# A change to a kernel

A Trainium2 kernel in raw Bass. Each change is traced through the code before it is run; then its result is given, and at the end why.

## The inputs

From the reference program:

~~~python
D_MODEL = 1024
BATCH = 1
SEQ = 512
DEPTH = 1
MEM_LEN = 256
ROPE_THETA = 500000.0
EPS = 1e-6
NEG = -1e30
Q_BLOCK = 128
N_BRANCH = 3
BRANCH_WIDTH = 512
A_HEADS = 8
A_HEAD_DIM = 64
A_ROT = A_HEAD_DIM // 4
IDX_HEADS = 8
IDX_DIM = 64
IDX_ROT = IDX_DIM // 4
TOPK_MAX = 256
B_HEADS = 8
B_NOPE = 64
B_ROPE = 32
B_VDIM = 64
B_QK = B_NOPE + B_ROPE
B_Q_RANK = 384
B_KV_RANK = 256
M_HEADS = 4
M_HEAD_DIM = 128
SPLITS = (
    A_HEADS * A_HEAD_DIM,
    A_HEADS * A_HEAD_DIM,
    A_HEADS * A_HEAD_DIM,
    IDX_HEADS * IDX_DIM,
    IDX_DIM,
    IDX_HEADS,
    BRANCH_WIDTH,
    B_Q_RANK,
    B_KV_RANK,
    B_ROPE,
    BRANCH_WIDTH,
    M_HEADS * M_HEAD_DIM,
    BRANCH_WIDTH,
    N_BRANCH * D_MODEL,
)
D_IN = (4 * A_HEADS * A_HEAD_DIM + IDX_DIM + IDX_HEADS + BRANCH_WIDTH
        + B_Q_RANK + B_KV_RANK + B_ROPE + BRANCH_WIDTH
        + M_HEADS * M_HEAD_DIM + BRANCH_WIDTH + N_BRANCH * D_MODEL)
POOL_WINDOWS = (2, 4, 8, 16)
N_HEADS = 16
def setup_inputs(seed=0):
    out = dict(first_inputs(seed))
    for name, value in second_inputs(seed + 1).items():
        if name != "x":
            out[name + "_2"] = value
    return out
def setup_inputs(seed=0):
    import zlib
    import numpy as np
    out = dict(_drawn_inputs(seed))
    spreads = {}
    factors = {'g_norm': 8.0,
     'g_qn_a': 8.0,
     'g_kn_a': 8.0,
     'g_cq': 8.0,
     'g_ckv': 8.0,
     'g_qn_b': 8.0,
     'g_kn_b': 8.0,
     'g_mem': 8.0,
     'g_qn_m': 8.0,
     'g_kn_m': 8.0,
     'pe_k_2': 64.0,
     'pe_v_2': 30.28,
     'norm_mix_2': 8.0,
     'w_in_2': 5.917,
     'w_pool_2': 6.052,
     'pool_scale_2': 8.0,
     'w_ck1_2': 8.0,
     'w_ck2_2': 8.0,
     'w_cv1_2': 8.0,
     'w_cv2_2': 8.0,
     'w_proj_pool_2': 6.054,
     'w_proj_nsa_2': 8.0,
     'w_out_2': 5.795,
     'norm_mlp_2': 64.0,
     'w_ff1_2': 8.0,
     'w_ff2_2': 8.0}
    for name, (base, spread) in spreads.items():
        noise = np.random.default_rng([zlib.crc32(name.encode()), seed]).standard_normal(out[name].shape)
        drawn = base * np.exp(spread * noise) if base else spread * noise
        out[name] = __import__('jax').numpy.asarray(drawn.astype(out[name].dtype))
    for name, factor in factors.items():
        out[name] = (out[name] * factor).astype(out[name].dtype)
    return out
~~~

## The kernel

This version passes the check below. Parts that the changes do not touch are left out, as marked.

~~~python
from contextlib import ExitStack
import numpy as np
import concourse.bass as bass
from concourse import mybir
ALU = mybir.AluOpType
ACT = mybir.ActivationFunctionType
AX = mybir.AxisListType
F32 = mybir.dt.float32
F32R = mybir.dt.float32r
I32 = mybir.dt.int32
P = 128
S = 512
TT = S // P
D = 1024
KT = D // P
NEG = -1e30
TAKEN = -3e38
BIG = 3e38
EPS = 1e-6
TOPK = 128
TWO_PI = 2 * np.pi
ROUND = 1.5 * 2.0 ** 23
PI_LOW = 3.1415925
QA, KA, VA, QI, KI, WI, ZA, CQ, CKV, KR, ZB, QM, ZM, GATES = (
    0, 512, 1024, 1536, 2048, 2112, 2120, 2632, 3016, 3272, 3304, 3816, 4328, 4840)
IN1_W = GATES // 10
KVB, QB, KB, YTA, YTB, YTM = 0, 1024, 1792, 2760, ZB, ZM
GATED, MERGED, XRES = 512, 1536, 3816
U2, Q2, KC2, VC2, KS2, VS2, KW2, VW2, GN2, GATES2 = (
    0, 512, 1536, 1664, 1792, 1920, 2048, 2176, 2304, 2352)
IN2_W = GATES2 // 6
W1C = 2352
POOLC, WPOOLC = 3376, 3648
GATED2 = 512
NCMP = 31
HEADS = 8
# ... lines 37 to 44 stand in the diff
CMP_SHIFT, CMP_EXP, CMP_SUM, CMP_NORM, CMP_T = (3, 24), (4, 25), (5, 26), (6, 27), (8, 40)
SCORE_BANKS = (0, 1, 6, 7)
PAIR_GATE0, PAIR_UQ, PAIR_UKV, PAIR_GATE1, PAIR_MERGE, PAIR_OUT1, PAIR_IN2, PAIR_M2, PAIR_OUT2, PAIR_FF = (
    48, 52, 54, 58, 54, 90, 98, 122, 150, 158)
RING = 4
IN1_AT, IN1_COL, MEM_AT = (0, 1, 2, 3, 4, 5, 8, 9, 10, 11), (3, 4, 0, 1, 2, 5, 6, 7, 8, 9), (6, 7)
STRIP_GATE0, STRIP_UQ, STRIP_UKV, STRIP_GATE1, STRIP_MERGE, STRIP_OUT1, STRIP_IN2, STRIP_M2, STRIP_OUT2, STRIP_FF = (
    12, 13, 14, 17, 16, 28, 30, 36, 44, 46)
STRIPS = ("A" * 12 + "D" + "AAAA" + "D" + "DD" + "DDDD" * 2 + "DD" + "A" * 6 + "D" * 8 + "DD"
          + "D" + "DDD" * 7 + "DD")
PAIRS_OF = [4] * 13 + [2, 1, 2, 1] + [4] + [2, 2] + [4, 4, 2, 2] * 2 + [4] * 8 + [4, 4, 2, 2, 4, 4, 4, 4] + [4, 4] + [4] + [4, 2, 2] * 7 + [2, 2]
GROUPS = {}
GROUP_OF = []
for _name, _n, _who in (
        ("vec", 1, "A"), ("vec2", 1, "A"), ("mem", 4, "AD"), ("iq", 4, "AD"), ("ik", 1, "AD"), ("r1", 1, "A"),
        ("aq", 4, "A"), ("ak", 4, "A"), ("cq", 3, "AD"), ("ckv", 2, "AD"),
        ("b0", 8, "A"), ("b1", 8, ("A", "D")), ("mq", 4, "A"), ("mk", 2, "A"),
        ("ck", 1, "D"), ("cv", 1, "D"), ("rb", 1, "A"),
        ("ckh", 1, "D"), ("cvh", 1, "D"), ("ckt", 1, "A"), ("cvt", 1, "A"),
        ("kcmp", 1, "D"), ("vcmp", 1, "D"), ("pd", 4, "A"), ("kct", 1, "A"), ("py", 4, "A"),
        ("n0", 6, "AD"), ("n1", 6, "AD"), ("end", 0, "")):
    GROUPS[_name] = len(GROUP_OF)
    GROUP_OF += [_who] * _n if isinstance(_who, str) else list(_who) * (_n // 2)
LOW_GROUPS = ("iq", "ik", "r1", "cq", "ckv", "rb", "ckt", "cvt", "kcmp", "vcmp", "py", "n0")
def group_bank(name, n):
    return (2 if name in LOW_GROUPS else 6) + (GROUPS[name] + n) % 2
def strip_banks(s):
    first = 4 * ((s + (s <= STRIP_GATE1)) % 2)
    return slice(first, first + 4)
def groups_emptied(who, through):
    return sum(who in g for g in GROUP_OF[:through + 1])
def strip_end(s):
    return sum(PAIRS_OF[:s + 1])
def strips_emptied(who, through):
    return sum(who == g for g in STRIPS[:through + 1])
def at(i, count):
    if isinstance(i, int):
        return count(i)
    step = count(2) - count(1)
    return i * step + (count(1) - step)
def wait(eng, sem, value):
    if not isinstance(value, int) or value > 0:
        eng.wait_ge(sem, value)
def constants():
    p = np.arange(P)
    out = {"ident": np.eye(P)}
    causal = np.zeros((P, S))
    causal[:, S - P:] = np.where(p[None, :] <= p[:, None], 0.0, NEG)
    out["causal"] = causal
    inva = 500000.0 ** (-np.arange(0, 16, 2) / 16)
    invb = 500000.0 ** (-np.arange(0, 32, 2) / 32)
    out["inv"] = np.tile(np.concatenate([inva, invb])[None], (P, 1))
    pos = (np.arange(TT)[None, :] * P + p[:, None]).astype(np.float64)
    inv2 = 10000.0 ** (-np.arange(0, 64, 2) / 64)
    ang = (pos[:, :, None].astype(np.float32) * inv2.astype(np.float32)).astype(np.float64)
    out["cos2"], out["sin2"] = np.cos(ang).reshape(P, -1), np.sin(ang).reshape(P, -1)
    end = p * 16 + 31
    angc = (end[:, None].astype(np.float32) * inv2.astype(np.float32)).astype(np.float64)
    out["cosc"], out["sinc"] = np.cos(angc), np.sin(angc)
    end = np.arange(NCMP) * 16 + 31
    cmask = np.full((P, TT, 32), NEG)
    cmask[:, :, :NCMP] = np.where(end[None, None, :] <= pos[:, :, None], 0.0, NEG)
    out["cmask"] = cmask.reshape(P, -1)
    out["anyc"] = (pos >= 31).astype(np.float64)
    first, rest, halo = (np.zeros((P, 4, n)) for n in (P, P, 16))
    for g, w in enumerate(WINDOWS):
        for t in range(P):
            lo = max(0, t - w + 1)
            first[lo:t + 1, g, t] += 1.0 / min(t + 1, w)
            rest[lo:t + 1, g, t] += 1.0 / w
            first[t, g, t] -= 1.0
# ... lines 116 to 121 left out
def two_block_kernel(
# ... lines 123 to 126 left out
    with ExitStack() as ctx:
# ... lines 128 to 231 left out
        sums = place("sums", [P, 8])
        rsum = place("rsum", [P, 8])
# ... lines 234 to 237 left out
        probs_c = proj[:, :, POOLC:POOLC + 256]
# ... lines 239 to 246 left out
        bank = [ctx.enter_context(nc.psum_tensor(f"bank{i}", [P, 512], F32)) for i in range(8)]
        VEC = dict(norm=0, mem=8, qb=16, kb=17, qa=18, ka=19, qm=20, km=21,
                   mix=22, mlp=30, pool=38, cq=42, ckv=45, pek=47, pev=63)
        names = (
# ... lines 251 to 257 left out
            "scores", "masked", "exps", "rsums", "normed", "probs_t", "copied_a", "copied_d", "applied", "o_emptied",
            "cmp_scores", "cmp_evicted", "cmp_turned", "cmp_taken", "cmp_shifted", "cmp_exp", "cmp_rsum", "cmp_normed", "cmp_t", "cmp_copied_a", "cmp_copied_d",
# ... lines 260 to 262 left out
        sem = {n: ctx.enter_context(nc.semaphore(n)) for n in names}
        landed = [ctx.enter_context(nc.semaphore(f"landed{i}")) for i in range(RING)]
        UNITS, PASSES = [], []
        STAGE_UNITS, STAGE_PASSES = {}, {}
        def add_pass(stage, units, **empty):
            STAGE_UNITS.setdefault(stage, [len(UNITS), 0])
            STAGE_PASSES.setdefault(stage, [len(PASSES), 0])
            for j, u in enumerate(units):
                UNITS.append(dict(dict(start=True, stop=True, gate=None, k_lo=None), **u,
                                  pas=len(PASSES), first=j == 0, last=j == len(units) - 1))
            PASSES.append(dict(last=len(UNITS) - 1, **empty))
            STAGE_UNITS[stage][1] = len(UNITS)
# ... lines 275 to 288 left out
        for pair in range(HEADS // 2):
            add_pass("a", [unit(h, i, q=q_t[half_rows(h), pair, i * P:(i + 1) * P],
                                k=k_t[half_rows(h), pair, 0:(i + 1) * P], mask=allow_mask(i), n=(i + 1) * P,
                                v=[proj[:, t, VA + 64 * h:VA + 64 * h + 64] for t in range(i + 1)], scale=64 ** -0.5)
                           for i in LARGE_SMALL for h in (2 * pair, 2 * pair + 1)],
# ... lines 294 to 306 left out
        def nsa_unit(g, pair, i, kind, odd):
            h = 2 * pair + odd
            u = dict(q=queries2[g][h][:, i * P:(i + 1) * P], scale=64 ** -0.5, start=i == LARGE_SMALL[0] and kind == 1, stop=kind == 2,
# ... lines 310 to 315 left out
        for g in range(2):
            for pair in range(HEADS // 2):
                add_pass("n", [nsa_unit(g, pair, i, kind, odd)
                               for large, small in (LARGE_SMALL[0:2], LARGE_SMALL[2:4])
                               for kind in (1, 2) for i in (large, small) for odd in range(2)],
                         z=None, y=proj[:, pair, Q2 + S * g:Q2 + S * g + S])
        def sc_slots(stage):
            if stage == "a":
                more = [proj[:, t, QA:QA + S] for t in range(4)]
            elif stage == "n":
# ... lines 326 to 329 left out
        def prob_slots(stage):
# ... lines 331 to 333 left out
            elif stage == "n":
# ... lines 335 to 341 left out
        ORDER["n"].insert(ORDER["n"].index(p_n + CMP_KEYS), "keys")
        ORDER["n"].insert(ORDER["n"].index(p_n + CMP_ROWS), "rows")
        def entry(stage, pos):
            order = ORDER[stage]
            return order[pos] if 0 <= pos < len(order) else None
        def is_step(e):
            return e is not None and e not in ("keys", "rows")
        def applied_at(stage, pos):
            if stage not in TOGETHER:
# ... lines 351 to 353 left out
            return [p for p in (entry(stage, q) for q in both) if is_step(p)]
        def turns_first(stage, pos):
            return stage in TOGETHER and pos % 2 == 0
# ... lines 357 to 367 left out
        def _(sp):
# ... lines 369 to 449 left out
            for j in range(6):
                c = (j + 3) % 6 * IN2_W
                for q in range(4):
# ... lines 453 to 459 left out
                    elif j == 2:
                        sp.dma_start(w1v[:, 4 * q:4 * q + 4, :],
                                     w_cv1_2[0, S * q:S * q + S, :].rearrange("(l p) c -> p l c", p=P)).then_inc(sem["w1v_in"], 16)
                    elif j == 3 and q == 0:
                        for k, w in enumerate((w_ck2_2, w_cv2_2)):
                            sp.dma_start(wc2[:, k], w[0].rearrange("(j p) c -> p j c", p=P)).then_inc(sem["wc2_in"], 16)
                    elif j == 3 and q == 1:
                        sp.dma_start(proj[:, 0:4, POOLC:POOLC + 272], pool_d).then_inc(sem["pool_in"], 16)
                    elif j == 3 and q == 2:
                        sp.dma_start(proj[:, 0:4, WPOOLC:WPOOLC + P], w_pool_2[0].rearrange("g c d -> c g d"))\
                          .then_inc(sem["wpool_in"], 16)
                    elif j == 4:
# ... lines 472 to 479 left out
            sp.wait_ge(sem["applied"], len(UNITS))
# ... lines 481 to 506 left out
        def _(pool):
# ... lines 508 to 530 left out
            def attention(stage):
                slots, SC = sc_slots(stage), SC_OF[stage]
                u0 = STAGE_UNITS[stage][0]
                for u in range(*STAGE_UNITS[stage]):
                    w = UNITS[u]
                    if stage == "n" and u - u0 in (2 * CMP_NORM[0], 2 * CMP_NORM[1]):
                        g = CMP_NORM.index((u - u0) // 2)
# ... lines 538 to 543 left out
                    v = slots[u % SC][:, 0:w["n"]]
                    pool.wait_ge(sem["rsums"], u // 2 + 1)
                    gate = 1.0 if w["gate"] is None else w["gate"]
                    pool.tensor_scalar(v, v, rsum[:, u % SC:u % SC + 1], gate, ALU.mult, ALU.mult)\
                        .then_inc(sem["normed"], 1)
# ... lines 549 to 593 left out
        def _(pe):
# ... lines 595 to 598 left out
            def group(name, n, work):
# ... lines 600 to 604 left out
                work(bank[group_bank(name, n)]).then_inc(sem["group_done"], 1)
            def enter_strips(name, passes):
# ... lines 607 to 609 left out
                wait(pe, sem["o_emptied"], passes)
# ... lines 611 to 629 left out
            def strip_products(s, p0, tiles, halves, kt0, x_parts, width, feature_major, first=True, last=True,
                               tok=TT, before=None):
                x_hi, x_lo = x_parts
                for q in range(tiles):
# ... lines 634 to 637 left out
                    for kk in range(n_half):
# ... lines 639 to 643 left out
                        for b in range(tok):
                            dst = bank[strip_banks(s)][b]
# ... lines 646 to 672 left out
            def turn_x(r, k):
# ... lines 674 to 677 left out
                transposes([(proj[:, t, XRES + P * k:XRES + P * k + P], P, P) for t in range(TT)])(bank[k if r else k % 4])\
# ... lines 679 to 685 left out
            def raw_parts(r):
                def before(kt):
# ... lines 688 to 697 left out
                    if r == 2 and kt == 7:
                        pe.wait_ge(sem["r_spread"], 2)
                        transposes([(r_cols[:, t, :], P, P) for t in range(TT)])(bank[4]).then_inc(sem["r_turned"], 1)
                return before
            def scores(u, b):
                w = UNITS[u]
                o = bank[b][:, 0:w["k"].shape[-1]]
# ... lines 705 to 708 left out
            def step_scores(stage, pos):
                p, banks = entry(stage, pos), score_banks(stage, pos)
# ... lines 711 to 744 left out
            def index_scores(part):
                def before(kt):
                    if kt == 2:
                        strip_left(2 + part)
                    if kt >= 2:
                        for n in (12 * part + 2 * kt - 4, 12 * part + 2 * kt - 3):
# ... lines 751 to 753 left out
                            o, q = bank[4 * (1 - part) + n % 4][:, 0:(i + 1) * P], q_parts[:, h, i * P:(i + 1) * P]
# ... lines 755 to 757 left out
            def turn_z(n, first):
                pe.wait_ge(sem["z_ready"], n + 1)
                wait(pe, sem["zt_emptied"], 4 * n)
                c = (ZA, ZB, ZM)[n]
                for k in range(4):
                    transposes([(proj[:, t, c + P * k:c + P * k + P], P, P) for t in range(TT)])(bank[first + k])\
# ... lines 764 to 816 left out
            def turn(u, src):
                n_all = UNITS[u]["n"]
                for t in range(-(-n_all // P)):
                    n = min(P, n_all - t * P)
                    ins = pe.transpose(bank[2 + u % 2][0:n, t * P:(t + 1) * P], src[:, t * P:t * P + n], ident)
                ins.then_inc(sem["probs_t"], 1)
            def apply_tile(u, t, src):
                w = UNITS[u]
                nt = len(w["v"])
                n = min(P, w["n"] - t * P)
                ins = pe.matmul(bank[4 + w["pas"] % 2][w["rows"], w["cols"]], w["v"][t], src[0:n, t * P:(t + 1) * P],
# ... lines 828 to 830 left out
            def compressed_keys(g, banks):
                for quad in range(2):
                    for j in range(4):
                        ins = pe.matmul(bank[banks[quad]][32 * j:32 * j + 32, :], kc_t[:, g, :],
                                        queries2[g][4 * quad + j].bitcast(F32), start=True, stop=True, skip_group_check=True)
                    ins.then_inc(sem["cmp_scores"], 1)
            def compressed_rows(g, banks):
                for quad in range(2):
                    pe.wait_ge(sem["cmp_evicted"], 2 * g + quad + 1)
                    transposes([(cmp_rows[:, quad, i * P:i * P + P], P, P) for i in range(TT)])(bank[banks[quad]])\
                        .then_inc(sem["cmp_turned"], 1)
            def turn_compressed(g, quad, first_pass):
# ... lines 843 to 845 left out
                else:
                    pe.wait_ge(sem["cmp_copied_a"], g + 1)
                for i in range(TT):
                    ins = pe.transpose(bank[4 + (first_pass + 1) % 2][:, i * P:(i + 1) * P],
                                       proj[:, i, KC2 + P * quad:KC2 + P * quad + P], ident)
                ins.then_inc(sem["cmp_t"], 1)
            def apply_compressed(g, k, pas):
                pe.wait_ge(sem["cmp_copied_a"], g + 1)
                pe.wait_ge(sem["cmp_copied_d"], g + 1)
                quad, half_ = k // 2, k % 2
                pe.matmul(bank[4 + pas % 2][:], v_c[:, 2 * g + half_, :], probs_c[:, :, P * quad:P * quad + P],
                          start=False, stop=False, skip_group_check=True)
            def turn_step(stage, pos):
                p, sc_of, SC = entry(stage, pos), sc_slots(stage), SC_OF[stage]
                if is_step(p):
                    wait_copied(pe, 2 * p - 2)
                    wait_copied(pe, 2 * p - 1)
                    for u in (2 * p, 2 * p + 1):
                        pe.wait_ge(sem["normed"], u + 1)
                        turn(u, sc_of[u % SC])
            def attention(stage):
                p0, p1 = pairs_in(stage)
                prob_of = prob_slots(stage)
                LAG_T = LAG_T_OF[stage]
                LAG_PV = LAG_T + 1
                nsa = stage == "n"
                entrance = {"a": (STRIP_GATE0, 3, 4, 1), "b0": (STRIP_GATE1, 2, 3, 2),
                            "n": (STRIP_M2 + 3, 3, 4, 3)}.get(stage, (0, -1, -1, 0))
                for pos in range(len(ORDER[stage]) + LAG_PV):
                    e, two_back = entry(stage, pos), entry(stage, pos - 2)
# ... lines 876 to 879 left out
                    if turns_first(stage, pos):
                        turn_step(stage, pos - LAG_T)
                    if e is not None and pos >= AHEAD[stage]:
                        if two_back == "keys":
                            pe.wait_ge(sem["cmp_evicted"], 4)
                        elif two_back == "rows":
                            pe.wait_ge(sem["cmp_taken"], 4)
                        elif two_back is not None:
                            wait(pe, sem["masked"], 2 * two_back + 2)
                        if e == "keys":
                            compressed_keys(1, score_banks(stage, pos))
                        elif e == "rows":
# ... lines 892 to 894 left out
                    if nsa and is_step(e):
                        for g in range(2):
                            if e - p0 - CMP_T[g] in (0, 1):
                                turn_compressed(g, e - p0 - CMP_T[g], UNITS[2 * p0]["pas"] + 4 * g)
                    if not turns_first(stage, pos):
                        turn_step(stage, pos - LAG_T)
                    for p in applied_at(stage, pos - LAG_PV):
# ... lines 902 to 904 left out
                        w = UNITS[one]
                        if w["first"] and w["pas"] >= 2:
                            pe.wait_ge(sem["o_emptied"], w["pas"] - 1)
                        p_one, p_two = prob_of[one % len(prob_of)], prob_of[two % len(prob_of)]
                        if nsa and UNITS[two]["last"]:
                            apply_compressed((p - p0) // PER_GROUP, (p - p0) // 8 % 4, w["pas"])
                        if w["rows"] != UNITS[two]["rows"]:
# ... lines 912 to 914 left out
                        else:
                            for t in range(len(w["v"])):
                                apply_tile(one, t, p_one)
                            for t in range(len(UNITS[two]["v"])):
# ... lines 919 to 1118 left out
            def last_strip(buf, s, p0):
# ... lines 1120 to 1123 left out
                for t in range(TT):
                    c = slice(t * P, t * P + P)
                    for kt in range(4):
                        slot = (p0 + kt // 2) % RING
                        wh, wl = w_hi[:, slot, kt % 2, :], w_lo[:, slot, kt % 2, :]
                        for j, (lhs, rhs) in enumerate(((h_hi[:, kt, c], wh), (h_hi[:, kt, c], wl), (h_lo[:, kt, c], wh))):
                            ins = pe.matmul(bank[4 * (s % 2) + t][:], lhs, rhs, start=kt == 0 and j == 0,
# ... lines 1131 to 1151 left out
        def _(act):
# ... lines 1153 to 1155 left out
            def part_hi(p, slot, halves, width):
                act.wait_ge(landed[slot], p // RING * 16 + 16 if isinstance(p, int) else (p + (RING - slot)) * 4)
                act.activation(w_hi[:, slot, 0:halves, 0:width], raw[:, slot, 0:halves, 0:width], ACT.Copy)\
# ... lines 1159 to 1165 left out
            def group_wait(name, n):
                act.wait_ge(sem["group_done"], GROUPS[name] + n + 1)
                return bank[group_bank(name, n)]
            def strip_wait(i, s):
                act.wait_ge(sem["pair_used"], at(i, lambda j: strip_end(s(j))))
                sx = s(i if isinstance(i, int) else 1)
                return bank[strip_banks(sx)]
            def turned_hi(r, k, v, pair=None):
# ... lines 1174 to 1176 left out
                act.mul(xt_hi[:, k, :], bank[k if r else k % 4][:], vec[:, v + k:v + k + 1]).then_inc(sem["xt_hi"], 1)
            def row_squares(t, src, c, before):
                wait(act, sem["squares"], before)
# ... lines 1180 to 1200 left out
            def queries_hi(name, k, parts):
                b = group_wait(name, k)
                act.activation(parts[2 * k][0:64], b[0:64, :], ACT.Copy)
                act.activation(parts[2 * k + 1][64:128], b[64:128, :], ACT.Copy).then_inc(sem["group_a"], 1)
            def keys_hi(name, k, r, parts):
                b = group_wait(name, k)
                act.activation(parts[0][0:64], b[r, :], ACT.Copy)
                act.activation(parts[0][64:128], b[r, :], ACT.Copy).then_inc(sem["group_a"], 1)
            def index_relu(n0):
                for n in range(n0, n0 + 4):
# ... lines 1211 to 1214 left out
                    act.activation(sc[:, n % 4, 0:w], bank[(4 if n < 12 else 0) + n % 4][:, 0:w], ACT.Relu, scale=64 ** -0.5)\
# ... lines 1216 to 1220 left out
            def turned_z(n, c, first):
                act.wait_ge(sem["zt_done"], 4 * n + 4)
                for k in range(4):
                    act.mul(proj[:, k, c:c + S], bank[first + k][:], 0.5).then_inc(sem["zt_emptied"], 1)
# ... lines 1225 to 1245 left out
            act.activation(vec[:, 0:16], b[:, 0:16], ACT.Copy).then_inc(sem["group_a"], 1)
# ... lines 1247 to 1269 left out
            act.activation(vec[:, 16:79], b[:, 0:63], ACT.Copy).then_inc(sem["group_a"], 1)
# ... lines 1271 to 1286 left out
            act.activation(r_rows1[:], b[:], ACT.Copy).then_inc(sem["group_a"], 1)
# ... lines 1288 to 1315 left out
            act.activation(sq_km[:], kvm[:, :, 0:S], ACT.Square).then_inc(sem["sq_made"], 1)
            for p in range(31, 35):
                in1_hi(p)
            empty_mem(1)
            in1_hi(35)
            act.wait_ge(sem["emptied_a"], strips_emptied("A", IN1_AT[4]))
            head_squares()
            for p in range(36, 39):
                in1_hi(p)
            empty_in1(6)
            in1_hi(39)
            rank_squares()
            for p in range(40, 43):
                in1_hi(p)
            empty_in1(7)
            gate_tanh(1, ZB, 7)
            in1_hi(43)
            roots(0, stat, 64)
            for p in range(44, 47):
                in1_hi(p)
            act.wait_ge(sem["cq_squares"], 8)
            empty_in1(8)
            act.wait_ge(sem["emptied_a"], strips_emptied("A", IN1_AT[8]))
            act.activation(sq_m[:], proj[:, :, QM:QM + S], ACT.Square).then_inc(sem["sq_made"], 1)
            in1_hi(47)
            to_rows("q", 0, q_t)
            to_rows("q", 1, q_t)
            roots(1, stat2, 32)
            to_rows("q", 2, q_t)
            to_rows("q", 3, q_t)
            next_hi(PAIR_GATE0, S)
            to_rows("k", 0, k_t)
            to_rows("k", 1, k_t)
            next_hi(PAIR_GATE0 + 1, S)
            to_rows("k", 2, k_t)
            to_rows("k", 3, k_t)
            next_hi(PAIR_GATE0 + 2, S)
            turned_z(0, ZA, 4)
            empty_in1(9)
            next_hi(PAIR_GATE0 + 3, S)
            for k in range(2):
                ranks_hi("cq", k, cq_hi)
            ranks_hi("cq", 2, cq_hi)
            ranks_hi("ckv", 0, ckv_hi)
            part_hi(PAIR_UQ, PAIR_UQ % RING, 2, 384)
            gate_tanh(2, ZM, 9)
            ranks_hi("ckv", 1, ckv_hi)
            part_hi(PAIR_UQ + 1, (PAIR_UQ + 1) % RING, 1, 384)
            def attention(stage):
                p0, p1 = pairs_in(stage)
                sc_of, prob_of, SC = sc_slots(stage), prob_slots(stage), SC_OF[stage]
                LAG_T = LAG_T_OF[stage]
                nsa = stage == "n"
                def exps(u):
                    act.wait_ge(sem["masked"], u + 1)
                    v = sc_of[u % SC][:, 0:UNITS[u]["n"]]
                    act.activation(v, v, ACT.Exp, scale=-1.0, bias=negmax[:, u % SC:u % SC + 1],
                                   accum_out=sums[:, u % SC:u % SC + 1]).then_inc(sem["exps"], 1)
                def copy_turned(p):
                    if is_step(p):
                        u = 2 * p + 1
                        w = UNITS[u]
                        act.wait_ge(sem["probs_t"], u + 1)
                        wait(act, sem["applied"], u - len(prob_of) + 1)
                        n, r = (w["n"], P) if w["n"] >= P else (P, w["n"])
                        act.activation(prob_of[u % len(prob_of)][0:r, 0:n], bank[2 + u % 2][0:r, 0:n], ACT.Copy)\
                           .then_inc(sem["copied_a"], 1)
                for pos in range(len(ORDER[stage]) + LAG_T):
                    e, p = entry(stage, pos), entry(stage, pos - LAG_T)
                    if turns_first(stage, pos):
# ... lines 1386 to 1392 stand in the diff
                    if not is_step(e):
                        continue
                    exps(2 * e + 1)
                    if nsa and e - p0 in CMP_EXP:
                        act.wait_ge(sem["cmp_shifted"], CMP_EXP.index(e - p0) + 1)
                        act.activation(sc_c, sc_c, ACT.Exp).then_inc(sem["cmp_exp"], 1)
                    if nsa and e - p0 in CMP_T:
                        g = CMP_T.index(e - p0)
                        act.wait_ge(sem["cmp_t"], 2 * g + 1)
                        o = bank[4 + (UNITS[2 * p0]["pas"] + 4 * g + 1) % 2][:].rearrange("p (t n) -> p t n", t=TT)
                        act.activation(probs_c[:, :, 0:P], o, ACT.Copy).then_inc(sem["cmp_copied_a"], 1)
                    if stage == "m" and e - p0 in (3, 4, 5, 6):
                        t = e - p0 - 3
                        if t == 0:
                            act.wait_ge(sem["o_emptied"], STAGE_PASSES["b1"][1])
                        act.activation(ys_a[0][:, t, :], proj[:, t, YTA:YTA + S], ACT.Copy).then_inc(sem["ysa_hi"], 1)
                    if nsa and e - p0 in (8, 12):
                        next_hi(PAIR_M2 + (14 if e - p0 == 8 else 15), S)
            def keep_compressed(g, banks):
                for quad in range(2):
                    act.wait_ge(sem["cmp_scores"], 2 * g + quad + 1)
                    act.mul(cmp_rows[:, quad, :], bank[banks[quad]][:], 64 ** -0.5).then_inc(sem["cmp_evicted"], 1)
            attention("a")
            yt = {"ya": proj[:, :, YTA:YTA + S], "yb": proj[:, :, YTB:YTB + S], "ym": proj[:, :, YTM:YTM + S]}
            def empty_uq(b):
                banks = strip_wait(0, lambda j: STRIP_UQ + 2 * b)
                for t in range(TT):
                    ins = act.activation(proj[:, t, QB + 384 * b:QB + 384 * b + 384], banks[t][:, 0:384], ACT.Copy)
                ins.then_inc(sem["emptied_a"], 1)
                act.wait_ge(sem["emptied_a"], strips_emptied("A", STRIP_UQ + 2 * b))
                act.activation(sq_q[:], proj[:, :, QB + 384 * b:QB + 384 * b + 384], ACT.Square).then_inc(sem["b_squares"], 1)
            def empty_ukv(b):
                banks = strip_wait(0, lambda j: STRIP_UKV + 2 * b)
                for t in range(TT):
                    ins = act.activation(proj[:, t, KVB + S * b:KVB + S * b + S], banks[t][:], ACT.Copy)
                ins.then_inc(sem["emptied_a"], 1)
                act.wait_ge(sem["emptied_a"], strips_emptied("A", STRIP_UKV + 2 * b))
                act.activation(sq_k[:].rearrange("p t (h d) -> p t h d", h=4),
                               proj[:, :, KVB + S * b:KVB + S * b + S].rearrange("p t (h d) -> p t h d", h=4)[:, :, :, 0:64],
                               ACT.Square).then_inc(sem["b_squares"], 1)
            def head_gain(r, h, who):
                b = group_wait(f"b{r}", 2 * h + (who == "k"))
                dst, g = (k_t, VEC["kb"]) if who == "k" else (q_t, VEC["qb"])
                act.mul(dst[0:96, h, :], b[0:96, :], vec[0:96, g:g + 1]).then_inc(sem["group_a"], 1)
            next_hi(PAIR_UKV, S)
            part_hi(PAIR_UQ + 3, (PAIR_UQ + 3) % RING, 2, 384)
            act.wait_ge(sem["o_emptied"], STAGE_PASSES["a"][1])
            act.activation(yt["ya"], proj[:, :, ZA:ZA + S], ACT.Copy).then_inc(sem["y_moved"], 1)
            empty_uq(0)
            part_hi(PAIR_UQ + 4, (PAIR_UQ + 4) % RING, 1, 384)
            next_hi(PAIR_UKV + 3, S)
            empty_ukv(0)
            next_hi(PAIR_GATE1, S)
            roots(2, stat, 32)
            empty_uq(1)
            next_hi(PAIR_GATE1 + 1, S)
            next_hi(PAIR_GATE1 + 2, S)
            empty_ukv(1)
            next_hi(PAIR_GATE1 + 3, S)
            turned_z(1, ZB, 4)
            roots(3, stat, 32)
            act.preload_act_table(ACT.Exp)
            for h in range(4):
                head_gain(0, h, "q")
                head_gain(0, h, "k")
                if h in (1, 3):
                    next_hi(PAIR_MERGE + 8 + h // 2, S)
            turned_z(2, ZM, 4)
            attention("b0")
            next_hi(PAIR_MERGE + 10, S)
            next_hi(PAIR_MERGE + 11, S)
            for h in range(4):
                head_gain(1, h, "q")
            attention("b1")
            for k in range(4):
                b = group_wait("mq", k)
                act.mul(q_t[:, k, :], b[:], vec[:, VEC["qm"]:VEC["qm"] + 1]).then_inc(sem["group_a"], 1)
            for k in range(2):
                b = group_wait("mk", k)
                act.mul(k_t[:, 2 * k:2 * k + 2, 0:256], b[:].rearrange("p (a n) -> p a n", a=2), vec[:, VEC["km"]:VEC["km"] + 1])\
                   .then_inc(sem["group_a"], 1)
            attention("m")
            def gated1(b):
                return proj[:, 2 * b:2 * b + 2, GATED:GATED + D]
# ... lines 1477 to 1484 left out
            for n, name in enumerate(("ya", "yb", "ym")):
                if n:
                    act.activation(ys[n % 2][0][:], yt[name], ACT.Copy).then_inc(sem["ys_hi"], 1)
# ... lines 1488 to 1544 left out
            def mean_out(g):
                b = group_wait("pd", g)
                act.activation(d_t[:, g, :], b[:], ACT.Copy).then_inc(sem["group_a"], 1)
# ... lines 1548 to 1568 left out
            act.activation(r_rows[:], b[:], ACT.Copy).then_inc(sem["group_a"], 1)
# ... lines 1570 to 1594 left out
            for g in range(2):
                for r in (slice(0, 64), slice(64, 128)):
                    ins = act.activation(kc_t[r, g, :], b[64 * g:64 * g + 64, 0:32], ACT.Copy)
# ... lines 1598 to 1608 left out
            act.activation(pool_parts[0], proj[:, :, U2:U2 + S], ACT.Copy).then_inc(sem["ys_hi"], 1)
# ... lines 1610 to 1630 left out
            for half_ in range(2):
                ins = act.activation(yn_hi[:, 4 * half_:4 * half_ + 4, :], yn[:, :, S * half_:S * half_ + S], ACT.Copy)
# ... lines 1633 to 1657 left out
            act.activation(r_rows[:], bank[4][:], ACT.Copy).then_inc(sem["r_kept"], 1)
# ... lines 1659 to 1678 left out
        def _(dve):
# ... lines 1680 to 1684 left out
            def group_wait(name, n):
                dve.wait_ge(sem["group_done"], GROUPS[name] + n + 1)
                return bank[group_bank(name, n)]
            def strip_wait(i, s):
                dve.wait_ge(sem["pair_used"], at(i, lambda j: strip_end(s(j))))
                sx = s(i if isinstance(i, int) else 1)
                return bank[strip_banks(sx)]
# ... lines 1692 to 1702 left out
            def over_rms(k, src, n):
                dve.wait_ge(sem["root_made"], k + 1)
                r, m, z = rstd[:, 0:n], src[:, 0:n], newton[:, 0:n]
                step(dve.reciprocal(r, r))
# ... lines 1707 to 1717 left out
            def turned_lo(r, k, v):
                dve.wait_ge(sem["xt_hi"], 8 * r + k + 1)
                dve.scalar_tensor_tensor(xt_lo[:, k, :], bank[k if r else k % 4][:], vec[:, v + k:v + k + 1],
# ... lines 1721 to 1817 left out
            keys_lo("ik", 0, half_rows(0), index_keys)
            index = {1: allow[:, 0:256], 2: allow[:, 256:640], 3: allow[:, 640:1152]}
            for n, (i, h) in enumerate((i, h) for i in range(1, TT) for h in range(HEADS)):
                dve.wait_ge(sem["ix_relu"], n + 1)
                if h:
                    dve.wait_ge(sem["ix_acc"], n)
                w = (i + 1) * P
                dve.scalar_tensor_tensor(index[i], sc[:, n % 4, 0:w], wi8[:, i, h:h + 1],
                                         causal_mask(i) if h == 0 else index[i], ALU.mult, ALU.add)\
                   .then_inc(sem["ix_acc"], 1)
            dve.wait_ge(sem["ix_acc"], 24)
            for r in range(TOPK // 8):
                for i in range(1, TT):
                    step(dve.max(m8[:], index[i]))
                    step(dve.match_replace(index[i], m8[:], index[i], TAKEN))
            for i in range(1, TT):
                step(dve.tensor_scalar(index[i], index[i], 0.5 * TAKEN, NEG, ALU.is_gt, ALU.mult))
                step(dve.tensor_tensor(index[i], index[i], causal_mask(i), ALU.add))
            def silu(n):
                z = proj[:, :, (ZA, ZB, ZM)[n]:(ZA, ZB, ZM)[n] + S]
                dve.wait_ge(sem["z_tanh"], n + 1)
                dve.scalar_tensor_tensor(z, z_tanh[n][:], 1.0, z, ALU.add, ALU.mult)\
                   .then_inc(sem["z_ready"], 1)
            dve.wait_ge(sem["sq_made"], 2)
            head_sums(sq_a[:], 0, 16, stat)
            mean_of(stat, 0, 64, 64).then_inc(sem["mean_made"], 1)
            silu(0)
            head_sums(sq_km[:], 0, 4, stat2)
            in1_emptied(6)
            kr = proj[:, :, KR:KR + 32]
            s_ = junk[:, 0:P].rearrange("p (t n) -> p t n", t=TT)
            step(dve.tensor_tensor(s_, kr, kr, ALU.mult))
            step(dve.tensor_reduce(kr_sq[:], s_, AX.X, ALU.add))
            step(dve.tensor_tensor(kr, kr, rows["kb"][0][:].unsqueeze(1).to_broadcast([P, TT, 32]), ALU.mult))
            step(rotate_heads(KR, 1, 32, 0, 16, cosb, sinb, rot_scratch(64)))
            over_rms(0, stat, 64)
            head_scale(heads(QA, 16, 64), 16, 64, 0)
            for k, c in enumerate((QA, KA)):
                v = heads(c, 8, 64)
                rotate_gained(v[:, :, :, 0:8], v[:, :, :, 8:16],
                              [gained_a[:, 4 * k + j].unsqueeze(2).to_broadcast([P, TT, 8, 8]) for j in range(4)],
                              [z.rearrange("p (t h n) -> p t h n", t=TT, h=8) for z in rot_scratch(256)])
            dve.sem_inc(sem["qk_ready"], 1)
            silu(1)
            gain_angles(gained, rows["qb"][0], cosb, sinb)
            dve.wait_ge(sem["sq_made"], 3)
            dve.wait_ge(sem["cq_squares"], 8)
            head_sums(sq_m[:], 16, 4, stat2)
            mean_of(stat2, 0, 8, P)
            mean_of(stat2, 8, 4, 384)
            mean_of(stat2, 12, 4, 256)
            mean_of(stat2, 16, 16, P).then_inc(sem["mean_made"], 1)
            over_rms(1, stat2, 32)
            for n, (c, w) in enumerate(((CQ, 384), (CKV, 256))):
                v = proj[:, :, c:c + w]
                step(dve.tensor_tensor(v, v, rstd[:, 8 + 4 * n:12 + 4 * n].unsqueeze(2).to_broadcast([P, TT, w]), ALU.mult))
            dve.sem_inc(sem["cq_ready"], 1)
            head_scale(kvm[:, :, 0:512].rearrange("p t (h d) -> p t h d", h=4), 4, P, 0)
            head_scale(heads(QM, 4, P), 4, P, 16)
            def mask_step(stage, pos):
                p, sc_of, SC = entry(stage, pos), sc_slots(stage), SC_OF[stage]
                for u, b in zip((2 * p, 2 * p + 1), score_banks(stage, pos)):
                    w = UNITS[u]
                    dve.wait_ge(sem["scores"], u + 1)
                    wait(dve, sem["probs_t"], u - SC + 1)
                    dve.tensor_tensor_reduce(sc_of[u % SC][:, 0:w["n"]], bank[b][:, 0:w["n"]], w["mask"],
                                             -w["scale"], BIG, ALU.add, ALU.min, negmax[:, u % SC:u % SC + 1])\
                       .then_inc(sem["masked"], 1)
            def attention(stage):
                p0, p1 = pairs_in(stage)
                sc_of, prob_of, SC = sc_slots(stage), prob_slots(stage), SC_OF[stage]
# ... lines 1889 to 1894 stand in the diff
                        w = UNITS[u]
                        dve.wait_ge(sem["probs_t"], u + 1)
                        wait(dve, sem["applied"], u - len(prob_of) + 1)
                        n, r = (w["n"], P) if w["n"] >= P else (P, w["n"])
                        dve.tensor_copy(prob_of[u % len(prob_of)][0:r, 0:n], bank[2 + u % 2][0:r, 0:n])\
# ... lines 1900 to 1924 stand in the diff
                        dve.wait_ge(sem["ysa_hi"], t + 1)
                        dve.tensor_tensor(ys_a[1][:, t, :], proj[:, t, YTA:YTA + S], ys_a[0][:, t, :].bitcast(F32), ALU.subtract)\
                           .then_inc(sem["ysa_lo"], 1)
                    if nsa and is_step(e):
                        for g in range(2):
                            if e - p0 == CMP_SHIFT[g]:
                                shift_compressed(g)
                            if e - p0 == CMP_SUM[g]:
                                sum_compressed(g)
                            if e - p0 == CMP_T[g] + 1:
                                dve.wait_ge(sem["cmp_t"], 2 * g + 2)
                                o = bank[4 + (UNITS[2 * p0]["pas"] + 4 * g + 1) % 2][:].rearrange("p (t n) -> p t n", t=TT)
                                dve.tensor_copy(probs_c[:, :, P:2 * P], o).then_inc(sem["cmp_copied_d"], 1)
                    p = entry(stage, pos - LAG_EMPTY)
                    if is_step(p) and UNITS[2 * p + 1]["last"]:
                        empty(UNITS[2 * p + 1]["pas"])
            def take_compressed(g, banks):
                mask = col["cmask"].rearrange("p (t n) -> p t n", t=TT).unsqueeze(2).to_broadcast([P, TT, 4, 32])
                for quad in range(2):
                    dve.wait_ge(sem["cmp_turned"], 2 * g + quad + 1)
                    dve.tensor_tensor(sc_c[:, :, 4 * quad:4 * quad + 4],
                                      bank[banks[quad]][:].rearrange("p (t h n) -> p t h n", t=TT, h=4),
                                      mask, ALU.add).then_inc(sem["cmp_taken"], 1)
            def shift_compressed(g):
                dve.wait_ge(sem["cmp_taken"], 2 * g + 2)
                step(dve.tensor_reduce(cmax[:], sc_c, AX.X, ALU.max))
                dve.tensor_tensor(sc_c, sc_c, cmax[:].unsqueeze(3).to_broadcast([P, TT, HEADS, 32]), ALU.subtract)\
                   .then_inc(sem["cmp_shifted"], 1)
            def sum_compressed(g):
                dve.wait_ge(sem["cmp_exp"], g + 1)
                step(dve.tensor_reduce(csum[:], sc_c, AX.X, ALU.add))
                step(dve.reciprocal(csum[:], csum[:]))
                dve.tensor_tensor(csum[:], csum[:], gsig[:, :, 24 * g:24 * g + 24:3], ALU.mult).then_inc(sem["cmp_rsum"], 1)
            def empty(q):
                w = PASSES[q]
                dve.wait_ge(sem["applied"], w["last"] + 1)
                o = bank[4 + q % 2][:]
                if w["z"] is None:
                    dve.tensor_copy(w["y"], o).then_inc(sem["o_emptied"], 1)
                else:
                    dve.tensor_tensor(w["y"], o, w["z"], ALU.mult).then_inc(sem["o_emptied"], 1)
            for name, parts, v, n in (("cq", (cq_hi, cq_lo), "cq", 3), ("ckv", (ckv_hi, ckv_lo), "ckv", 2)):
                for k in range(n):
                    b = group_wait(name, k)
                    dve.wait_ge(sem["group_a"], groups_emptied("A", GROUPS[name] + k))
                    dve.scalar_tensor_tensor(parts[1][:, k, :], b[:], vec[:, VEC[v] + k:VEC[v] + k + 1],
                                             parts[0][:, k, :].bitcast(F32), ALU.mult, ALU.subtract)\
                       .then_inc(sem["group_d"], 1)
            silu(2)
            def scale_gates1(s, g, first_half=False):
                banks = strip_wait(0, lambda j: s)
                for m in (2, 3, 0, 1):
                    ins = dve.tensor_tensor(g(m), banks[m][:], r_rows1[:], ALU.mult)
                    if m == 3 and first_half:
                        ins.then_inc(sem["gate_half"], 1)
                ins.then_inc(sem["emptied_d"], 1)
            dve.wait_ge(sem["group_a"], groups_emptied("A", GROUPS["r1"]))
            for k in range(2):
                mask_step("a", k)
            attention("a")
            for r in range(2):
                dve.wait_ge(sem["b_squares"], 2 * r + 1)
                head_sums(sq_q[:], 0, 4, stat)
                dve.wait_ge(sem["b_squares"], 2 * r + 2)
                head_sums(sq_k[:], 16, 4, stat)
                k_stat = stat[:, 16:32].rearrange("p (t h) -> p t h", t=TT)
                step(dve.tensor_tensor(k_stat, k_stat, kr_sq[:].unsqueeze(2).to_broadcast([P, TT, 4]), ALU.add))
                mean_of(stat, 0, 32, 96).then_inc(sem["mean_made"], 1)
                over_rms(2 + r, stat, 32)
                qb, kb = heads(QB + 384 * r, 4, 96), heads(KB + 384 * r, 4, 96)
# ... lines 1995 to 2186 left out
            def hidden(i, parity, s, f):
                banks = strip_wait(i, s)
                wait(dve, sem["h_hi"], at(i, f))
                wait(dve, sem["h_lo"], at(i, f))
# ... lines 2191 to 2218 left out
            for t in range(TT):
                dve.wait_ge(sem["tile_done"], t + 1)
                v = proj[:, t, XRES + S:XRES + 2 * S]
                dve.tensor_tensor(v, v, bank[4 * ((STRIP_FF + 23) % 2) + t][:], ALU.add).then_inc(sem["x_added"], 1)
# ... lines 2223 to 2245 left out
~~~

## The check

Each version is built for the chip and then run in the instruction-level simulator with its race detector on. The run must end, and the outputs must be finite and agree with the reference within bounds. A version can fail by a data race, a semaphore race, a deadlock, NaN or inf, wrong values, a read of memory that it has not written, or a refusal by the build. The simulator fills memory that was never written with NaN and refuses most reads of bytes that still belong to an earlier tile. The race detector takes semaphore waits and drains, with what follows from them, as order. Queue order serves between TensorE's matmuls and transposes, except in the row-tile case below; on another engine it does not order a compute instruction's write after an earlier compute instruction's read, whatever the distance. It also counts as data races, when nothing orders them, two engines on one PSUM bank and 32-partition quadrant, reads included; two matmuls from different row tiles of one tiling mode into one bank and quadrant; and two Pool instructions in which different Q7 cores both read or both write the same 16 partitions, the cores being counted from each operand's start partition. A wait on an engine's compute instruction covers its earlier compute instructions. Most reads of SBUF or PSUM bytes last written under another tensor's name are refused, padding included.

## Change 1, to the kernel above

~~~diff
--- before.py
+++ after.py
@@ -37,8 +37,8 @@
 WINDOWS = (2, 4, 8, 16)
 SC_OF = {"a": 8, "n": 8, "b0": 6, "b1": 6, "m": 6}
 LAG_T_OF = {"a": 3, "n": 3, "b0": 2, "b1": 2, "m": 2}
+LARGE_SMALL = (3, 0, 2, 1)
 TOGETHER = "an"
-LARGE_SMALL = (3, 0, 2, 1)
 PER_GROUP = 32
 AHEAD = {"a": 2, "b0": 2, "b1": 0, "m": 0, "n": 2}
 CMP_KEYS, CMP_ROWS = 22, 23
@@ -1386,7 +1386,9 @@
                         copy_turned(p)
                     if is_step(e):
                         exps(2 * e)
-                    if not turns_first(stage, pos):
+                    if turns_first(stage, pos):
+                        copy_turned(entry(stage, pos + 1 - LAG_T))
+                    elif stage not in TOGETHER:
                         copy_turned(p)
                     if e == "keys":
                         keep_compressed(1, score_banks(stage, pos))
@@ -1889,6 +1891,12 @@
                 LAG_T = LAG_T_OF[stage]
                 LAG_EMPTY = LAG_T + 2
                 nsa = stage == "n"
+                def sums_inverse(p):
+                    if is_step(p):
+                        c = 2 * p % SC
+                        dve.wait_ge(sem["exps"], 2 * p + 2)
+                        wait(dve, sem["normed"], 2 * p + 2 - SC)
+                        dve.reciprocal(rsum[:, c:c + 2], sums[:, c:c + 2]).then_inc(sem["rsums"], 1)
                 def copy_turned(p):
                     if is_step(p):
                         u = 2 * p
@@ -1900,25 +1908,23 @@
                            .then_inc(sem["copied_d"], 1)
                 for pos in range(len(ORDER[stage]) + LAG_EMPTY):
                     e = entry(stage, pos)
+                    if pos == AHEAD[stage]:
+                        sums_inverse(entry(stage, pos - 1))
                     if pos == AHEAD[stage] and stage == "a":
                         scale_gates1(STRIP_GATE0, lambda m: mix2[:, m, :], first_half=True)
                     if pos == AHEAD[stage] and stage == "b0":
                         scale_gates1(STRIP_GATE1, lambda m: mix2[:, 4 + m, :], first_half=True)
                     if pos == AHEAD[stage] and nsa:
                         weigh(STRIP_M2 + 3, True, None, None, first_half=True)
-                    if turns_first(stage, pos):
+                    if stage in TOGETHER:
                         copy_turned(entry(stage, pos - LAG_T))
                     if e == "rows":
                         take_compressed(1, score_banks(stage, pos))
                     if is_step(e) and pos >= AHEAD[stage]:
                         mask_step(stage, pos)
-                    p = entry(stage, pos - 1)
-                    if is_step(p):
-                        c = 2 * p % SC
-                        dve.wait_ge(sem["exps"], 2 * p + 2)
-                        wait(dve, sem["normed"], 2 * p + 2 - SC)
-                        dve.reciprocal(rsum[:, c:c + 2], sums[:, c:c + 2]).then_inc(sem["rsums"], 1)
-                    if not turns_first(stage, pos):
+                    if pos != AHEAD[stage]:
+                        sums_inverse(entry(stage, pos - 1))
+                    if stage not in TOGETHER:
                         copy_turned(entry(stage, pos - LAG_T))
                     if stage == "m" and is_step(e) and e - p0 in (4, 5, 6, 7):
                         t = e - p0 - 4
~~~

### Trace

1. Hunks in order.
 - `LARGE_SMALL` moves above `TOGETHER`; its value is unchanged.
 - ACT `attention`: in stages "a" and "n", an even `pos` now copies `entry(pos-3)`, runs `exps(2e)`, then copies `entry(pos-2)`; an odd `pos` copies nothing. Touches `probs_t`, `applied`, `copied_a`, bank 3 and the prob slots.
 - DVE: the reciprocal becomes `sums_inverse(p)` (`exps`, `normed`, `rsums`, `rsum`, `sums`).
 - DVE loop: at `pos == AHEAD` the reciprocal comes before the gate scaling. In "a" and "n" `copy_turned` leads every trip.

2. Constants. `LARGE_SMALL` is read only after both definitions, so the swap changes nothing.

3. Is any ACT copy lost or repeated? Trip 2 copies none and step 0; trip 4 copies steps 1 and 2; trip 6 copies 3 and 4. For an even length L, trip L+2 copies entry L-1 and then a missing entry. For an odd L, trip L+1 copies L-1. Each entry is copied once and in order. Stages b0, b1 and m take the `elif` and stay as they were.

4. `sums_inverse` before `scale_gates1`, pos 2: it waits `exps` >= 2p+2 for step 1. ACT issues those at pos 1, after `masked`. For "a", the printed `mask_step("a", k)` for k in 0, 1 precedes `attention("a")`, so the masks are already issued. The reciprocal keeps both of its waits, `exps` and `normed`. For b1 and m, `AHEAD` is 0 and `entry(-1)` is None. For b0 and n the early masks are in lines left out.

5. DVE copy first at an odd pos, e.g. pos 5: it copies step 2 and waits `probs_t` 5. PE turns step 2 at its pos 5, after scores that need `masked` of step 3, a mask DVE made at pos 3. `normed` of step 2 needs the reciprocal of DVE pos 3. That is all earlier, so no cycle forms.

6. ACT's early copy at an ordinary even pos, e.g. 4: after `exps(8)` it waits `probs_t` >= 6 for step 2 (u = 5). PE turns step 2 at pos 5, as `turn_step(stage, pos - LAG_T)` follows the scores at odd positions. That turn needs `copied` of step 1, which ACT made first in trip 4 and DVE makes at trip 4, and `normed` of step 2, already possible. Scores at pos 5 need `masked` of step 3. ACT's `exps(9)` is not needed. Ordinary trips get through.

7. So ACT trip k (even) now depends on PE trip k+1. Does anything in PE trip k+1, ahead of its turn, need what ACT makes late in trip k? Candidate one is `keys` at pos 22: ACT copies entry 20 before `keep_compressed(1)`. PE turns step 20 at pos 23, and `cmp_evicted` is first awaited at pos 24 (`two_back == "keys"`). This closes.

8. Candidate two is `CMP_T = (8, 40)`. The insertions land before steps 22 and 23, so step 8 sits at pos 8 with the base order consecutive (its construction is left out). ACT at pos 8 now issues:
 - `copy_turned` of step 5;
 - `exps(16)`;
 - `copy_turned(entry(stage, 6))`, u = 13, waiting `probs_t` at the stage's base + 14;
 - `exps(17)`;
 - then `act.wait_ge(sem["cmp_t"], 2 * g + 1)` and the copy that increments `cmp_copied_a` to 1.

9. PE at pos 9 is odd: scores of step 9, then `e - p0 - CMP_T[0]` = 1 gives `turn_compressed(0, 1, ...)`. Its printed else branch is `pe.wait_ge(sem["cmp_copied_a"], g + 1)`, so a wait for 1. Only afterwards comes `if not turns_first(stage, pos): turn_step(stage, pos - LAG_T)`, which turns step 6 and brings `probs_t` to that +14.

10. Is the else branch really the one for quad 1? The condition is left out. Both quads transpose into the same bank, `4 + (first_pass + 1) % 2`, and ACT empties quad 0 from it with that very increment, while quad 0 could not wait for its own copy. The else branch is therefore quad 1.

11. Can another instruction break the cycle? `cmp_copied_a` is incremented in the printed code only by that ACT copy, behind `copy_turned` of step 6. `probs_t` is incremented only in PE `turn`, in unit order. ACT waits for PE's turn of step 6; PE waits for ACT's `cmp_copied_a`. Before the change ACT copied step 6 in trip 9, after trip 8's compressed copy, so this cycle did not exist. The second group repeats the pattern at step 40, pos 42 (also even), with the turn at PE pos 43.

12. Data hazards: the moved copies keep their `probs_t` and `applied` waits, and the reciprocal keeps `exps` and `normed`. No race shows in the printed lines.

13. Ranking: the cycle of steps 8 to 11 is met on every schedule in stage "n" and depends on no timing. The forecast is a hang. What remains uncertain is the left-out base order and the condition in `turn_compressed`.

Verdict before the run: it deadlocks (chance of passing: 4 in 100).

### Result

The version deadlocked.

~~~text
DeadlockException: Deadlock detected!
simulate(): machine quiescent with 25 timeline(s) still parked — deadlock:
  core 0 I-10518: parked on SemWait { wait: SyncWait { sync_type: semaphore, id: 173, ant_name: Some("probs_t"), wait_mode: sem_ge_imm, wait_value: Some(94), wait_reg: None }, receive_overhead_ns: 4 }
  core 0 I-1139: parked on SemWait { wait: SyncWait { sync_type: semaphore, id: 171, ant_name: Some("rsums"), wait_mode: sem_ge_imm, wait_value: Some(49), wait_reg: None }, receive_overhead_ns: 35 }
  core 0 I-12710: parked on SemWait { wait: SyncWait { sync_type: semaphore, id: 173, ant_name: Some("probs_t"), wait_mode: sem_ge_imm, wait_value: Some(93), wait_reg: None }, receive_overhead_ns: 11 }
[cut]
~~~

## Trying a fix

Steps 8 to 11 found it. Stage "n" starts at step 40, so `probs_t` 94 is ACT's copy of relative step 6, 93 DVE's, and Pool's `rsums` 49 step 8's. PE's `cmp_copied_a` park is cut. Turning step 6 before `turn_compressed` breaks the cycle.

~~~diff
--- before.py
+++ after.py
@@ -893,10 +893,10 @@
                         else:
                             step_scores(stage, pos)
+                    if not turns_first(stage, pos):
+                        turn_step(stage, pos - LAG_T)
                     if nsa and is_step(e):
                         for g in range(2):
                             if e - p0 - CMP_T[g] in (0, 1):
                                 turn_compressed(g, e - p0 - CMP_T[g], UNITS[2 * p0]["pas"] + 4 * g)
-                    if not turns_first(stage, pos):
-                        turn_step(stage, pos - LAG_T)
                     for p in applied_at(stage, pos - LAG_PV):
                         one, two = 2 * p, 2 * p + 1
~~~

At PE position 9 the turn of relative step 6 needs only earlier copies and `normed`; it then releases ACT, whose compressed copy lets quad 1 proceed. Position 43 follows the same order. The turns and the compressed transposes use different banks and keep their waits. The `keys` and `rows` positions also close. The remaining risk is a left-out wait or a race in the rest of stage "n", which the hang hid. Chance of passing: 88 in 100.

The patched version passed the check.

The run confirms that turning step 6 ahead of `turn_compressed` frees stage "n"; the patched version was not run on a chip. It cures the cycle, and every line of the change stays. At positions 9 and 43 quad 1's transposes now follow PE's turn. The stage's start at step 40 rests partly on left-out lines. That PE's park stands in the cut part of the message is an inference. The patch only moves PE's turn ahead of the `turn_compressed` loop, so its pass places the park in that call, whose printed else branch waits for `cmp_copied_a`.

## Why change 1 failed

The rule comes from the code: an engine's stream stops at an unmet `wait_ge`, and here each increment stood behind the other wait. Before the change, ACT copied step 6 in trip 9, after trip 8's compressed copy, which protected PE's order of `turn_compressed` before `turn_step`. A chip would hang too (not run).

The trace in hindsight. The forecast was right. Steps 8 to 11 decided it, with step 7 asking the right question first. Step 8 rested on the left-out base order and step 10 inferred the left-out condition in `turn_compressed`. The message's numbers fit both, and the passing run supports them, though the printed part of the message does not show PE's wait. The second group's cycle at relative step 40 follows from the same code, but the failing run never got that far; the patched version removes it too, since the reordered lines loop over both entries of `CMP_T`.

To carry over. When an instruction that waits is moved earlier in one engine's stream, list every increment of that engine that it now precedes and used to follow. Check whether the instruction that meets its wait depends on one of them, directly, through its own engine's earlier waits or through another engine, above all in trips with special work such as `CMP_T`.
